# A change to a kernel

A Trainium2 kernel in Tile. Each change is traced through the code before it is run; then its result is given, and at the end why.

## The inputs

From the reference program:

~~~python
D_MODEL = 1024
BATCH = 1
SEQ = 512
DEPTH = 2
N_A_LAYERS = DEPTH // 2
N_B_LAYERS = DEPTH - N_A_LAYERS
N_HEADS = 16
HEAD_DIM = 64
N_KV_GROUPS = 4
HEADS_PER_GROUP = N_HEADS // N_KV_GROUPS
D_FF = 4 * D_MODEL
CONV_WIDTH = 3
CMP_BLOCK = 32
CMP_STRIDE = 16
SEL_BLOCK = 64
SEL_TOP_N = 16
WINDOW = 512
PHI_HIDDEN = 256
N_BUCKETS = 32
MAX_DISTANCE = 128
Q_BLOCK = 128
EPS = 1e-6
NEG_INF = -1e30
FORCED_SCORE = 1e9
kernel_name = "yoco_shortconv_nsa_hybrid"
_drawn_inputs = setup_inputs
def setup_inputs(seed: int = 0) -> dict:
    key = jax.random.key(seed)
    ks = jax.random.split(key, 22)
    f32 = jnp.float32
    D, H, G, dh = D_MODEL, N_HEADS, N_KV_GROUPS, HEAD_DIM
    def nrm(k, shape, scale):
        return jax.random.normal(k, shape, f32) * scale
    return {
        "x": nrm(ks[0], (BATCH, SEQ, D), 1.0),
        "rel_bias": nrm(ks[1], (N_BUCKETS, H), 0.5),
        "norm_mix": 1.0 + nrm(ks[2], (DEPTH, D), 0.1),
        "norm_mlp": 1.0 + nrm(ks[3], (DEPTH, D), 0.1),
        "mlp_w1": nrm(ks[4], (DEPTH, D, D_FF), D ** -0.5),
        "mlp_w2": nrm(ks[5], (DEPTH, D_FF, D), 0.5 * D_FF ** -0.5),
        "a_w_in": nrm(ks[6], (N_A_LAYERS, D, 3 * D), D ** -0.5),
        "a_conv_w": nrm(ks[7], (N_A_LAYERS, CONV_WIDTH, D), CONV_WIDTH ** -0.5),
        "a_w_out": nrm(ks[8], (N_A_LAYERS, D, D), D ** -0.5),
        "kv_norm": 1.0 + nrm(ks[9], (D,), 0.1),
        "w_kv": nrm(ks[10], (D, 6 * G * dh), D ** -0.5),
        "cmp_pe_k": nrm(ks[11], (CMP_BLOCK, dh), 0.1),
        "cmp_pe_v": nrm(ks[12], (CMP_BLOCK, dh), 0.1),
        "phi_k_w1": nrm(ks[13], (CMP_BLOCK * dh, PHI_HIDDEN), (CMP_BLOCK * dh) ** -0.5),
        "phi_k_w2": nrm(ks[14], (PHI_HIDDEN, dh), PHI_HIDDEN ** -0.5),
        "phi_v_w1": nrm(ks[15], (CMP_BLOCK * dh, PHI_HIDDEN), (CMP_BLOCK * dh) ** -0.5),
        "phi_v_w2": nrm(ks[16], (PHI_HIDDEN, dh), PHI_HIDDEN ** -0.5),
        "b_w_qg": nrm(ks[17], (N_B_LAYERS, D, H * dh + 3 * H), D ** -0.5),
        "b_w_o": nrm(ks[18], (N_B_LAYERS, H * dh, D), (H * dh) ** -0.5),
        "final_norm": 1.0 + nrm(ks[19], (D,), 0.1),
    }
def setup_inputs(seed=0):
    import zlib
    import numpy as np
    out = dict(_drawn_inputs(seed))
    spreads = {}
    factors = {'kv_norm': 3.348, 'cmp_pe_k': 8.0, 'cmp_pe_v': 3.63}
    for name, (base, spread) in spreads.items():
        noise = np.random.default_rng([zlib.crc32(name.encode()), seed]).standard_normal(out[name].shape)
        drawn = base * np.exp(spread * noise) if base else spread * noise
        out[name] = __import__('jax').numpy.asarray(drawn.astype(out[name].dtype))
    for name, factor in factors.items():
        out[name] = (out[name] * factor).astype(out[name].dtype)
    return out
~~~

## The kernel

This version passes the check below. Parts that the changes do not touch are left out, as marked.

~~~python
import math
from contextlib import ExitStack
import numpy as np
import concourse.bass as bass
import concourse.tile as tile
from concourse import mybir
from concourse._compat import with_exitstack
F32 = mybir.dt.float32
F16 = mybir.dt.float16
AF = mybir.ActivationFunctionType
OP = mybir.AluOpType
PSUM = bass.MemoryType.PSUM
DRAM = bass.MemoryType.DRAM
S, D, F, H, G, DH = 512, 1024, 4096, 16, 4, 64
EPS = 1e-6
SW = 256.0
SW2 = 1024.0
SX = 4.0
SY = 16.0
SR = 16.0
SQ = 64.0
SK = 4.0
SP = 1024.0
SV = 16.0
SO = 16.0
SL = SQ * SK
NEG = -1e30 * SL
PAD = 143
EXT = PAD + S
TW = 528
def onehot_buckets():
    dist = np.arange(S).astype(np.int32)
    logd = np.log(np.maximum(dist, 1).astype(np.float32) / np.float32(16))
    large = 16 + (logd / np.float32(math.log(128 / 16)) * np.float32(16)).astype(np.int32)
    b = np.where(dist < 16, dist, np.minimum(large, 31))
    return (np.arange(32)[:, None] == b[None, :]).astype(np.float32)
@with_exitstack
def body(ctx, tc, x, rel_bias, norm_mix, norm_mlp, mlp_w1, mlp_w2, a_w_in, a_conv_w, a_w_out,
         kv_norm, w_kv, cmp_pe_k, cmp_pe_v, phi_k_w1, phi_k_w2, phi_v_w1, phi_v_w2,
         b_w_qg, b_w_o, final_norm, ident_c, onehot_c, out):
    nc = tc.nc
    PE, ACT, DVE, POOL = nc.tensor, nc.scalar, nc.vector, nc.gpsimd
    pool = lambda name, **k: tc.tile_pool(name=name, bufs=1, **k)
# ... lines 44 to 46 left out
    psum = ctx.enter_context(pool("psum", space=PSUM))
    dram = ctx.enter_context(pool("dram", space=DRAM))
    turn = [0]
    def bank(tag, shape=(128, 512)):
        n = {"a": 2, "b": 2, "c": 2, "d": 1, "e": 1}[tag]
        return psum.tile(list(shape), F32, name=tag, bufs=n)
    def acc():
        turn[0] += 1
        return bank("aabbcc"[turn[0] % 6])
    pieces = []
    def cols(w, c0, n, scale, k0=0, kn=8):
        pieces.append((w[k0 * 128:(k0 + kn) * 128, c0:c0 + n].rearrange("(c p) n -> p c n", p=128),
                       (kn, n), scale))
    def up_pair(w, m):
        v = w.rearrange("(c p) (j m n) -> p c j m n", p=128, j=2, n=128)
        for k in (0, 4):
            pieces.append((v[:, k:k + 4, :, m, :], (4, 256), SW))
    def down_blocks(w, p, half):
        v = w.rearrange("(j c p) n -> c p j n", j=2, p=128)
        for c in range(8 * half, 8 * half + 8, 2):
            pieces.append(([v[c + k, :, :, p * 256:(p + 1) * 256] for k in range(2)], None, SW2))
    def mlp_pieces(layer):
        for half in range(2):
            for p in range(8 * half, 8 * half + 8):
                up_pair(mlp_w1[layer], p)
            for p in range(4):
                down_blocks(mlp_w2[layer], p, half)
    def block(w, c0, scale=SW, k0=0, kn=8):
        for k in range(k0, k0 + kn, 4):
            cols(w, c0, 256, scale, k, 4)
# ... lines 77 to 79 left out
    for p in range(1, 4):
        for part in (1, 2, 0):
            block(a_w_in[0], part * D + p * 256)
    for p in range(4):
        block(a_w_out[0], p * 256)
    mlp_pieces(0)
    block(w_kv, 512)
    block(b_w_qg[0], 0)
    cols(b_w_qg[0], 1024, 48, SW)
    block(w_kv, 768)
    block(b_w_qg[0], 256)
    block(w_kv, 1024)
    block(w_kv, 1280)
    block(b_w_qg[0], 512)
    block(w_kv, 0)
    block(phi_k_w1, 0, SW, 0, 16)
    cols(phi_k_w2, 0, 64, SW, 0, 2)
    block(w_kv, 256)
    block(phi_v_w1, 0, SW, 0, 16)
    cols(phi_v_w2, 0, 64, SW, 0, 2)
    block(b_w_qg[0], 768)
    for g in range(0, 4, 2):
        for p in range(4):
            cols(b_w_o[0], p * 256, 256, SW, 2 * g, 4)
    mlp_pieces(1)
    NS, NW, AHEAD, PIECE = 3, 4, 2, 1024
    NS2, NW2, AHEAD2, PIECE2 = 3, 4, 3, 2048
    W_SUMS = ((OP.add, 4, 0, 2), (OP.subtract, 5, 4, 1), (OP.subtract, 6, 1, 0), (OP.subtract, 7, 3, 5))
    R_SUMS = ((OP.subtract, 4, 0, 1), (OP.subtract, 5, 2, 4), (OP.subtract, 6, 2, 0), (OP.subtract, 7, 3, 5))
    PRODUCTS = ((1, 1), (3, 3), (5, 5), (6, 6), (4, 4), (7, 2), (2, 7))
    staged, ready = {}, {}
    pos = {"dma": 0, "cv": 0, "use": 0}
    def blocked(i):
        return pieces[i][1] is None
    def load_piece():
        i = pos["dma"]
        if i >= len(pieces):
            return
        src, shape, _ = pieces[i]
        if shape is None:
            t = wk[0].tile([128, PIECE2], F32, name="wst2", bufs=NS2)
            for k, u in enumerate(src):
                nc.sync.dma_start(t[:, k * PIECE:k * PIECE + 512].rearrange("p (j n) -> p j n", j=2), u)
        else:
            t = wpool.tile([128, PIECE], F32, name="wst", bufs=NS)
            a, n = shape
            v = t[:, :a * n].rearrange("p (a n) -> p a n", a=a)
            if len(src.shape) == 4:
                v = v.rearrange("p a (j n) -> p a j n", j=2)
                for j in range(2):
                    nc.sync.dma_start(v[:, :, j], src[:, :, j])
            else:
                nc.sync.dma_start(v, src)
        staged[i] = t
        pos["dma"] += 1
    def convert_piece(step=1024):
        i = pos["cv"]
        if i >= len(pieces):
            return
        _, shape, sc = pieces[i]
        t = staged.pop(i)
        pos["cv"] += 1
        if shape is None:
# ... lines 143 to 145 left out
            hi, lo = (wk[0].tile([128, 2, 7, 128], F16, name=n, bufs=NW2) for n in ("whi2", "wlo2"))
# ... lines 147 to 150 left out
        else:
            a, n = shape
            hi = wpool.tile([128, PIECE], F16, name="whi", bufs=NW)
            lo = wpool.tile([128, PIECE], F16, name="wlo", bufs=NW)
            for s in range(0, a * n, step):
                e = min(s + step, a * n)
                w = t[:, s:e]
                ACT.activation(hi[:, s:e], w, AF.Copy, scale=sc)
                DVE.scalar_tensor_tensor(lo[:, s:e], w, sc, hi[:, s:e], op0=OP.mult, op1=OP.subtract)
                yield
            r = lambda w: w[:, :a * n].rearrange("p (a n) -> p a n", a=a)
            ready[i] = (r(hi), r(lo))
        while pos["dma"] < len(pieces):
# ... lines 164 to 167 left out
    def next_piece():
        i = pos["use"]
        pos["use"] += 1
        while i not in ready:
            for _ in convert_piece():
                pass
        return ready.pop(i)
    def ahead():
        while pos["cv"] < len(pieces) and pos["cv"] < pos["use"] + (AHEAD2 if blocked(pos["cv"]) else AHEAD):
            yield from convert_piece()
    def drain(gen):
        for _ in gen:
            pass
    first = tc.tile_pool(name="first", bufs=1)
    wk = [first.__enter__()]
    ones = const.tile([128, 1], F32, name="ones")
    DVE.memset(ones, 1.0)
    zero = const.tile([128, 1], F32, name="zero")
    DVE.memset(zero, 0.0)
    eps = const.tile([128, 1], F32, name="eps")
    DVE.memset(eps, EPS)
    idle = wk[0].tile([128, S], F16, name="idle")
    DVE.memset(idle, 0.0)
    def keep_busy(n):
        for _ in range(n):
            PE.matmul(bank("c"), idle[:, 0:128], idle, start=True, stop=True)
    keep_busy(7)
    warm = const.tile([128, 1], F32, name="warm")
    ACT.activation(warm, ones, AF.Square)
    ident = const.tile([128, 128], F32, name="ident")
    nc.sync.dma_start(ident, ident_c)
    vec_in = wk[0].tile([64, 128], F32, name="vec_in")
# ... lines 200 to 204 left out
    xt4 = wk[0].tile([128, 4, D], F32, name="xt")
    xt = [xt4[:, t] for t in range(4)]
    x4 = x[0].rearrange("(t p) d -> p t d", p=128)
    def load_x(c0, c1):
        hs = slice(c0 * 128, c1 * 128)
        nc.sync.dma_start(xt4[:, :, hs], x4[:, :, hs])
# ... lines 211 to 217 left out
    onehot = wk[0].tile([32, S], F32, name="onehot")
    nc.gpsimd.dma_start(onehot, onehot_c)
    relb = wk[0].tile([32, H], F32, name="relb")
    nc.gpsimd.dma_start(relb, rel_bias)
    pe_in = wk[0].tile([16, 2, 128], F32, name="pe_in")
    nc.gpsimd.dma_start(pe_in[:, 0], cmp_pe_k.rearrange("(c r) d -> c (r d)", r=2))
    nc.gpsimd.dma_start(pe_in[:, 1], cmp_pe_v.rearrange("(c r) d -> c (r d)", r=2))
    X = const.tile([128, 8, S], F32, name="X")
    vec = const.tile([128, 64], F32, name="vec")
# ... lines 227 to 231 left out
    def new_split(p, name, bufs=1):
        return tuple(p.tile([128, 8, S], F16, name=name + e, bufs=bufs) for e in "hl")
    def split_gain(dst, c, src, gname):
        g = vec[:, gain[gname] + c:gain[gname] + c + 1]
        hi = ACT.activation(dst[0][:, c], src, AF.Copy, scale=g)
        DVE.scalar_tensor_tensor(dst[1][:, c], src, g, dst[0][:, c], op0=OP.mult, op1=OP.subtract)
        return hi
    def rstd_of(ss):
        n = ss.shape[1]
        r = work.tile([128, n], F32, name="rs_r", bufs=2)
        ACT.activation(r, ss, AF.Sqrt, bias=eps, scale=1.0 / D)
        a = work.tile([128, n], F32, name="rs_a", bufs=2)
        DVE.tensor_scalar(a, ss, -0.5 / D, -0.5 * EPS, op0=OP.mult, op1=OP.add)
        DVE.reciprocal(r, r)
        t = work.tile([128, n], F32, name="rs_t", bufs=2)
        DVE.tensor_tensor(t, r, r, op=OP.mult)
        DVE.tensor_tensor(t, t, a, op=OP.mult)
        DVE.scalar_tensor_tensor(r, t, 1.5, r, op0=OP.add, op1=OP.mult)
        return r
    def broadcast_rows(r):
        p = bank("e")
        for t in range(4):
            PE.transpose(p[:, t * 128:(t + 1) * 128], r[:, t:t + 1].to_broadcast([128, 128]), ident)
        return p
    def row_tile(p, scale):
        t = work.tile([128, S], F32, name="rb", bufs=3)
        ACT.activation(t, p, AF.Copy, scale=scale)
        return t
    class SumSq:
        def __init__(self):
            self.acc = work.tile([128, S], F32, name="ssacc", bufs=1)
            self.n = 0
        def add(self, src):
            if self.n == 0:
                ACT.activation(self.acc, src, AF.Square)
            else:
                q = work.tile([128, S], F32, name="sq", bufs=1)
                ACT.activation(q, src, AF.Square)
                DVE.tensor_tensor(self.acc, self.acc, q, op=OP.add)
            self.n += 1
        def rstd(self):
            p = bank("d")
            for t in range(4):
                PE.matmul(p[:, t:t + 1], self.acc[:, t * 128:(t + 1) * 128], ones, start=True, stop=True)
            self.r = rstd_of(p[:, 0:4])
    def mm3(ps, w, xs, start, stop):
        PE.matmul(ps, w[0], xs[0], start=start, stop=False)
        PE.matmul(ps, w[0], xs[1], start=False, stop=False)
        PE.matmul(ps, w[1], xs[0], start=False, stop=stop)
    def pair(xs, ps, kn=8, mid=None):
        for c in range(kn):
            if c % 4 == 0:
                if c:
                    drain(ahead())
                w = next_piece()
            if c == 5 and mid:
                mid()
            for m in range(2):
                mm3(ps[m], [u[:, c % 4, m * 128:(m + 1) * 128] for u in w], [u[:, c] for u in xs],
                    c == 0, c == kn - 1)
    def ftile(name, bufs=2, n=S):
        return wk[0].tile([128, n], F32, name=name, bufs=bufs)
    def split_to(hi, lo, src, scale=1.0):
        ACT.activation(hi, src, AF.Copy, scale=scale)
        if scale == 1.0:
            DVE.tensor_tensor(lo, src, hi, op=OP.subtract)
        else:
            DVE.scalar_tensor_tensor(lo, src, scale, hi, op0=OP.mult, op1=OP.subtract)
    xs = new_split(wk[0], "x0")
    def x_chunk(c):
        p = bank("de"[c % 2])
        for t in range(4):
            last = PE.transpose(p[:, t * 128:(t + 1) * 128], xt[t][:, c * 128:(c + 1) * 128], ident)
        if c == 0:
            with tc.issue_after(last.ins):
                keep_busy(5)
        hi = split_gain(xs, c, p, "mix0")
        DVE.tensor_copy(X[:, c], p)
        return hi
    def x_rstd():
        ss0 = work.tile([128, 4], F32, name="ss0")
        for t in range(4):
            junk = wk[0].tile([128, D], F32, name="junk", bufs=1)
            ACT.activation(junk, xt[t], AF.Square, accum_out=ss0[:, t:t + 1])
        return rstd_of(ss0)
    ys = new_split(wk[0], "y")
    for p in range(4):
# ... lines 319 to 322 left out
            def first_pairs(dst, w, c):
                part = 1 if dst is pc else 2 if dst is pu else 0
                for m in range(2):
                    mm3(dst[m], [u[:, part, m * 128:(m + 1) * 128] for u in w], [u[:, c] for u in xs],
                        c == 0, c == 7)
# ... lines 328 to 344 left out
        if p == 1:
            ext = wk[0].tile([H, EXT], F32, name="ext")
# ... lines 347 to 350 left out
            ext_d = dram.tile([H, EXT], F32, name="ext_d")
            nc.scalar.dma_start(ext_d, ext)
            pet = const.tile([128, 2, 16], F32, name="pet")
# ... lines 354 to 390 left out
    def residual_in(ps, ch, scale):
        DVE.scalar_tensor_tensor(X[:, ch], ps, scale, X[:, ch], op0=OP.mult, op1=OP.add)
# ... lines 393 to 406 left out
    def mlp_up(xs, ss, rh, half, rb):
        turn[0] = 1
        for p in range(8):
# ... lines 410 to 416 left out
            t = wk[0].tile([128, 2, S], F32, name="ml_t", bufs=1)
            for m in range(2):
                DVE.scalar_tensor_tensor(t[:, m], ph[m], 0.0, rb, op0=OP.max, op1=OP.mult)
            z = wk[0].tile([128, 8, 256], F32, name="ml_z", bufs=2)
# ... lines 421 to 426 left out
    def combine(p, acc7, done):
# ... lines 428 to 431 left out
        both = X[:, 2 * p:2 * p + 2, n2]
        def stt(o, ps, y):
            DVE.scalar_tensor_tensor(o, ps, sc, y, op0=OP.mult, op1=OP.add)
        p1 = wk[0].tile([128, 256], F32, name="dn_p", bufs=1)
        ACT.activation(p1, P1, AF.Copy, scale=sc)
        wv = wk[0].tile([128, 2, 256], F32, name="dn_w", bufs=1)
# ... lines 438 to 440 left out
        E = DVE
# ... lines 442 to 446 left out
        E.tensor_tensor(both, both, wv, op=OP.add)
# ... lines 448 to 450 left out
        if done:
            yield from done(p)
    def mlp_down(rh, done, mid=None, last=None):
        post = iter(())
        for p in range(4):
            bk = [bank(g) for g in ("aabb" if p % 2 == 0 else "ccde")]
            acc7 = [bk[i // 2][:, (i % 2) * 256:(i % 2) * 256 + 256] for i in range(7)]
            def product(i, c, w):
                a, b = PRODUCTS[i]
                wh, wl = (u[:, a - 1] for u in w)
                xh, xl = (u[:, c, b - 1] for u in rh)
                other = i % 2 == 1
                PE.matmul(acc7[i], wh, xh, start=c == 0 and not other, stop=False, skip_group_check=other)
                PE.matmul(acc7[i], wh, xl, start=False, stop=False, skip_group_check=other)
                PE.matmul(acc7[i], wl, xh, start=False, stop=c == 7, skip_group_check=other)
# ... lines 466 to 486 left out
    def first_half(hp, xs, ss):
        rh = tuple(hp.tile([128, 8, 7, 256], F16, name=n) for n in ("rh", "rl"))
        rb = mlp_up(xs, ss, rh, 0, None)
        mlp_down(rh, None)
        mlp_up(xs, ss, rh, 1, rb)
        return rh
# ... lines 493 to 498 left out
        def done_a(p):
            for m in range(2):
                ss.add(X[:, 2 * p + m])
            for m in range(2):
                yield
                split_gain(xkv, 2 * p + m, X[:, 2 * p + m], "kv")
        mlp_down(rh, done_a)
    with pool("attn") as ap:
# ... lines 507 to 510 left out
        KD = ap.tile([128, 2, 2, G, S], F16, name="KD")
        VT = ap.tile([128, 4, 2, 512], F16, name="VT")
        GT = ap.tile([128, 4, 48], F32, name="GT")
        KC = ap.tile([128, 2, G, 32], F16, name="KC")
        VC = ap.tile([128, 2, G, 4, 64], F16, name="VC")
        Qs = {}
        TG, TC = {}, {}
        any_ = const.tile([128, 1], F32, name="any")
        DVE.memset(any_, 1.0)
        DVE.memset(any_[0:31], 0.0)
        hmask = const.tile([128, 4], F32, name="hmask")
# ... lines 522 to 525 left out
        def load_T(g):
            t = ap.tile([128, 4, TW], F32, name="T", bufs=2)
            nc.scalar.dma_start(t, bass.AP(tensor=ext_d.tensor, offset=ext_d.offset + 4 * g * EXT,
                                           ap=[[1, 128], [EXT, 4], [1, TW]]))
            TG[g] = t
            if g % 2 == 0:
                TC[g // 2] = ap.tile([128, 2, 4, 32], F32, name="Tc", bufs=2)
            DVE.tensor_copy(TC[g // 2][:, g % 2], t[:, :, 0:512:16])
        load_T(0)
        rbk = rbq = rtok = None
        def rows_after_first():
            nonlocal rbk, rbq, rtok
            r = ss.r
            pr = broadcast_rows(r)
            rbk = row_tile(pr, SK / (SW * SX))
            rbq = row_tile(pr, SQ / 8.0 / (SW * SX))
            rtok = ap.tile([128, 2, 4], F32, name="rtok")
            DVE.tensor_scalar(rtok[:, 0], r, SV / (SW * SX), None, op0=OP.mult)
            DVE.tensor_scalar(rtok[:, 1], r, 1.0 / (SW * SX), None, op0=OP.mult)
        def scaled(ps, rb):
            t = ftile("at_s", 3)
            DVE.tensor_tensor(t, ps, rb, op=OP.mult)
            return t
        lead_in = [True]
        oturn = [0]
        def obank():
            oturn[0] += 1
            return bank("de"[oturn[0] % 2])
        def abank():
            return acc() if lead_in[0] else bank("a")
# ... lines 556 to 571 left out
        def ahead_fine():
            while pos["cv"] < min(pos["use"] + AHEAD, len(pieces)):
                yield from convert_piece(512)
        def keys(br):
            po = yield from gated_pair(xkv, ss.rstd if rbk is None else None)
            if rbk is None:
                rows_after_first()
            for m in range(2):
                t = scaled(po[m], rbk)
                for s in range(2):
                    g, r = 2 * m + s, slice(64 * s, 64 * s + 64)
                    o = slice(64 - 64 * s, 128 - 64 * s)
                    ACT.activation(KD[r, br, 0, g], t[r], AF.Copy)
                    ACT.activation(KD[o, br, 0, g], t[r], AF.Copy)
                    DVE.tensor_tensor(KD[r, br, 1, g], t[r], KD[r, br, 0, g], op=OP.subtract)
                    DVE.tensor_tensor(KD[o, br, 1, g], t[r], KD[r, br, 0, g], op=OP.subtract)
                yield
        def values(br):
            ws = [next_piece(), next_piece()]
            cv = ahead_fine()
            b0, b1 = abank(), abank()
            ps = [b0[:, 0:256], b0[:, 256:512], b1[:, 0:256], b1[:, 256:512]]
            for t in range(4):
                for c in range(8):
                    lx = [u[:, c, t * 128:(t + 1) * 128] for u in xkv]
                    w = ws[c // 4]
                    PE.matmul(ps[t], lx[0], w[0][:, c % 4], start=c == 0, stop=False)
                    PE.matmul(ps[t], lx[0], w[1][:, c % 4], start=False, stop=False)
                    PE.matmul(ps[t], lx[1], w[0][:, c % 4], start=False, stop=c == 7)
                    next(cv, None)
                    yield 0.33
            drain(cv)
            for t in range(4):
                hi = VT[:, t, 0, br * 256:br * 256 + 256]
                lo = VT[:, t, 1, br * 256:br * 256 + 256]
                ACT.activation(hi, ps[t], AF.Copy, scale=rtok[:, 0, t:t + 1])
                DVE.scalar_tensor_tensor(lo, ps[t], rtok[:, 0, t:t + 1], hi, op0=OP.mult, op1=OP.subtract)
            yield
        def gates():
            w = next_piece()
            pg = abank()
            for t in range(4):
                for c in range(8):
                    lx = [u[:, c, t * 128:(t + 1) * 128] for u in xq]
                    o = pg[:, t * 48:(t + 1) * 48]
                    PE.matmul(o, lx[0], w[0][:, c], start=c == 0, stop=False)
                    PE.matmul(o, lx[0], w[1][:, c], start=False, stop=False)
                    PE.matmul(o, lx[1], w[0][:, c], start=False, stop=c == 7)
                yield
            for t in range(4):
                ACT.activation(GT[:, t], pg[:, t * 48:(t + 1) * 48], AF.Sigmoid, bias=zero, scale=rtok[:, 1, t:t + 1])
            DVE.tensor_scalar(GT, GT, SO / (SP * SV), None, op0=OP.mult)
            gc = GT[:, 0].rearrange("p (h b) -> p h b", b=3)[:, :, 0]
            DVE.tensor_scalar(gc, gc, any_, None, op0=OP.mult)
            yield
        def queries(g):
            po = yield from gated_pair(xq)
            q = ap.tile([128, 4, S], F16, name="Q", bufs=4)
            for m in range(2):
                t = scaled(po[m], rbq)
                for s in range(2):
                    h, r = 2 * m + s, slice(64 * s, 64 * s + 64)
                    o = slice(64 - 64 * s, 128 - 64 * s)
                    ACT.activation(q[r, h], t[r], AF.Copy)
                    POOL.tensor_tensor(q[o, h], t[r], q[r, h], op=OP.subtract)
                yield
            Qs[g] = q
        def raw(which):
            po = yield from gated_pair(xkv)
            kr = ap.tile([128, 2, 8, S], F16, name="big", bufs=1)
            DVE.memset(kr[:, :, 4], 0.0)
            DVE.memset(kr[64:128, :, 0:4, S - 1:S], 0.0)
            for half in range(2):
                at = slice(half, S, 64)
                split_to(kr[:, 0, 4, at], kr[:, 1, 4, at], pet[:, which, 8 * half:8 * half + 8], SK)
            for m in range(2):
                t = ftile("at_s", 3)
                by_stride = lambda a: a.rearrange("p (b r) -> p r b", r=16)
                DVE.tensor_tensor(t.rearrange("p (r b) -> p r b", r=16), by_stride(po[m]), by_stride(rbk),
                                  op=OP.mult)
                hl = ap.tile([128, 4, S], F16, name="kr_hl", bufs=1)[:, 0:2]
                split_to(hl[:, 0], hl[:, 1], t)
                for s in range(2):
                    g, r = 2 * m + s, slice(64 * s, 64 * s + 64)
                    nc.sync.dma_start(kr[0:64, :, g, :], hl[r])
                    nc.sync.dma_start(kr[64:128, :, g, 0:S - 32], hl[r, :, 32:S])
                    nc.sync.dma_start(kr[64:128, :, g, S - 32:S - 1], hl[r, :, 1:32])
                yield
            KRs[which] = kr
        KRs = {}
        def phi(which):
            kr = KRs[which]
            ph = [bank("a"), bank("a")]
            for quarter in range(4):
                w = next_piece()
                cv = ahead_fine()
                for c in range(4):
                    cc = 4 * quarter + c
                    at = 64 * (cc % 8) + cc // 8
                    rhs = [kr[:, hl, 0:5, at:at + 31] for hl in range(2)]
                    for m in range(2):
                        o = ph[m][:, 0:155].rearrange("p (g j) -> p g j", g=5)
                        mm3(o, [u[:, c, m * 128:(m + 1) * 128] for u in w], rhs, cc == 0, cc == 15)
                        next(cv, None)
                    yield 0.42
                drain(cv)
            hs = ap.tile([128, 2, 2, G, 32], F16, name="phi_h", bufs=1)
            DVE.memset(hs[:, :, :, :, 31:32], 0.0)
            for m in range(2):
                bias = ap.tile([128, 2], F32, name="phi_b", bufs=2)
                ACT.activation(bias[:, 0:1], ph[m][:, 124:125], AF.Copy)
                ACT.activation(bias[:, 1:2], ph[m][:, 124:125], AF.Copy, scale=0.5 / (SW * SK))
                t = ap.tile([128, G, 31], F32, name="phi_t", bufs=2)
                v = ph[m][:, 0:124].rearrange("p (g j) -> p g j", g=4)
                ACT.activation(t, v, AF.Tanh, bias=bias[:, 1:2], scale=0.5 / (SW * SK))
                ACT.activation(t, t, AF.Identity, bias=ones)
                DVE.scalar_tensor_tensor(t, v, bias[:, 0:1], t, op0=OP.add, op1=OP.mult)
                split_to(hs[:, m, 0, :, 0:31], hs[:, m, 1, :, 0:31], t, 0.5 * SR / (SW * SK))
            for _ in range(4):
                yield
            w = next_piece()
            if which == 0:
                pk = bank("c")
                w2 = [ap.tile([128, 2, 2, 64], F16, name=f"phi_w2{i}") for i in range(2)]
                for i in range(2):
                    for d in range(2):
                        DVE.tensor_copy(w2[i][:, :, d], w[i])
                for m in range(2):
                    mm3(pk[:, 0:128], [u[:, m].rearrange("p a b -> p (a b)") for u in w2],
                        [hs[:, m, i].rearrange("p g j -> p (g j)") for i in range(2)], m == 0, m == 1)
                split_to(KC[:, 0], KC[:, 1], pk[:, 0:128].rearrange("p (g j) -> p g j", g=4), SK / (SR * SW))
                yield
            else:
                pv = bank("c")
                hd = ap.tile([128, 4, S], F16, name="kr_hl", bufs=1).rearrange(
                    "p (m i) (g h n) -> p m i g h n", m=2, g=G, h=4)
                for m in range(2):
                    for i in range(2):
                        DVE.tensor_copy(hd[:, m, i], hs[:, m, i][:, :, None, :].to_broadcast([128, G, 4, 32]))
                for g in range(4):
                    o = pv[:, g * 64:(g + 1) * 64]
                    for m in range(2):
                        lh = [hd[:, m, i, g].rearrange("p h n -> p (h n)") for i in range(2)]
                        PE.matmul(o, lh[0], w[0][:, m], start=m == 0, stop=False)
                        PE.matmul(o, lh[0], w[1][:, m], start=False, stop=False)
                        PE.matmul(o, lh[1], w[0][:, m], start=False, stop=m == 1)
                for g in range(4):
                    t = ftile("at_s", 3)[:, 0:256].rearrange("p (h d) -> p h d", h=4)
                    DVE.tensor_tensor(t, pv[:, None, g * 64:(g + 1) * 64].to_broadcast([128, 4, 64]),
                                      hmask[:, :, None].to_broadcast([128, 4, 64]), op=OP.mult)
                    split_to(VC[:, 0, g], VC[:, 1, g], t)
                yield
            drain(ahead())
        done = set()
        oT = {}
        ss2 = SumSq()
        xm = None
        def out_proj(g):
            for p in range(4):
# ... lines 731 to 733 left out
                for c in range(4):
                    for m in range(2):
                        mm3(po[m], [u[:, c, m * 128:(m + 1) * 128] for u in w], [u[:, 2 * g + c] for u in ot],
                            c == 0, c == 3)
                        next(cv, None)
                        yield 0.65
                for m in range(2):
# ... lines 741 to 746 left out
                drain(cv)
        def marked(name, gen):
            yield from gen
            done.add(name)
        for k in (keys(0), marked("q0", queries(0)), gates()):
            drain(k)
        lead_in[0] = False
        og, parts, keep = {}, {}, {}
        def add_parts(g, n, qb, src, scale):
            if (g // 2, qb) not in og:
                og[g // 2, qb] = ap.tile([128, 2, 256], F32, name="o", bufs=6)
            dst = og[g // 2, qb][:, g % 2:g % 2 + n].rearrange("p g (h d) -> p (g h) d", d=64)
            nb, nh = src.shape[1], src.shape[2]
            was = [parts.get((g + i, qb), 0) for i in range(n)]
            assert n == 1 or len({w > 0 for w in was}) == 1
            for i in range(n):
                parts[g + i, qb] = was[i] + 1
            flat = lambda u: u.rearrange("p b h d -> p (b h) d")
            sc = scale[:, :, None].to_broadcast([128, nb * nh, 64])
            if not was[0] and nb == 1:
                DVE.tensor_tensor(dst, flat(src), sc, op=OP.mult)
                return
            t = ap.tile([128, 512], F32, name="o_t", bufs=1)[:, 0:nb * nh * 64].rearrange(
                "p (b h d) -> p b h d", b=nb, d=64)
            DVE.tensor_tensor(flat(t), flat(src), sc, op=OP.mult)
            if not was[0]:
                POOL.tensor_tensor(dst, t[:, 0], t[:, 1], op=OP.add)
            else:
                for b in range(nb):
                    POOL.tensor_tensor(dst, dst, t[:, b], op=OP.add)
        def all_parts(g):
            return 3 if g < 2 else 2
        def finish(g, n, qb):
            nonlocal ot
            if ot is None:
                o16 = ap.tile([128, 2, 8, S], F16, name="big", bufs=1)
                ot = (o16[:, 0], o16[:, 1])
            p = bank("c")
            for j in range(n):
                for i in range(2):
                    PE.transpose(p[:, (2 * j + i) * 128:(2 * j + i + 1) * 128],
                                 og[g // 2, qb][:, (g + j) % 2, i * 128:(i + 1) * 128], ident)
            d = [u[:, 2 * g:2 * (g + n), qb * 128:(qb + 1) * 128] for u in ot]
            split_to(d[0], d[1], p[:, 0:n * 256].rearrange("p (i q) -> p i q", i=2 * n))
            for j in range(n):
                finished[g + j] += 1
            if finished[0] == finished[1] == 4:
                done.add("o1")
        finished = [0] * 4
        class Full:
            def __init__(self, g, qb, br, heads):
                self.g, self.qb, self.br, self.heads = g, qb, br, heads
                self.nb = qb + 1
                self.nk = 128 * self.nb
                self.w = self.nk * len(heads)
            def need(self):
                return [f"q{self.g}"] + (["k1"] if self.br else [])
            def need3(self):
                return [f"v{self.br}"]
            def key(self):
                return (self.g, self.qb, self.br if self.g < 2 else None)
            def st0(self):
                g, qb, br, nk = self.g, self.qb, self.br, self.nk
                if self.key() not in keep:
                    keep[self.key()] = [None, ap.tile([128, 8], F32, name="l", bufs=6)]
                l = keep[self.key()][1]
                s = bank("b")
                for j, h in enumerate(self.heads):
                    q = Qs[g][:, h, qb * 128:(qb + 1) * 128]
                    o = s[:, j * nk:(j + 1) * nk]
                    PE.matmul(o, q, KD[:, br, 0, g, :nk], start=True, stop=False)
                    PE.matmul(o, q, KD[:, br, 1, g, :nk], start=False, stop=True)
                lg = ftile("at_s", 3)
                mn = ap.tile([128, 4], F32, name="at_m", bufs=3)
                self.p = ftile("at_p", 3)
                lo = 128 * qb + PAD
                for j, h in enumerate(self.heads):
                    w = slice(j * nk, (j + 1) * nk)
                    DVE.tensor_tensor_reduce(lg[:, w], s[:, w], TG[g][:, h, lo:lo - nk:-1], -1.0 / SL, 3e38,
                                             OP.add, OP.min, mn[:, j:j + 1])
                    ACT.activation(self.p[:, w], lg[:, w], AF.Exp, bias=mn[:, j:j + 1], scale=-1.0,
                                   accum_out=l[:, br * 4 + h:br * 4 + h + 1])
            def st1(self):
                pt = bank("c")
                for b in range(self.w // 128):
                    PE.transpose(pt[:, b * 128:(b + 1) * 128], self.p[:, b * 128:(b + 1) * 128], ident)
                self.pt = [ap.tile([128, S], F16, name=n, bufs=3)[:, :self.w] for n in ("at_ph", "at_pl")]
                self.ps = pt[:, :self.w]
                ACT.activation(self.pt[0], self.ps, AF.Copy, scale=SP)
            def st2(self):
                DVE.scalar_tensor_tensor(self.pt[1], self.ps, SP, self.pt[0], op0=OP.mult, op1=OP.subtract)
            def st3(self):
# ... lines 839 to 851 left out
                if self.heads[-1] == 3 and (br == 1 or g < 2):
                    b0, nb = (br, 1) if g < 2 else (0, 2)
                    by = lambda u: u.rearrange("p (b h) -> p b h", h=4)
                    rl = ap.tile([128, 8], F32, name="rl", bufs=2)[:, 0:4 * nb]
# ... lines 856 to 863 left out
            def st4(self):
                if self.last:
                    finish(self.g, 1, self.qb)
        class Cmp:
            def __init__(self, gp, qb):
                self.gp, self.qb = gp, qb
                self.n = 8 * qb + 8
            def need(self):
                return [f"q{2 * self.gp}", f"q{2 * self.gp + 1}", "cmp"]
            def need3(self):
                return []
            def st0(self):
                gp, qb, n = self.gp, self.qb, self.n
                s = bank("b")[:, 0:256].rearrange("p (h n) -> p h n", h=8)
                for j in range(8):
                    g, h = 2 * gp + j // 4, j % 4
                    q = Qs[g][:, h, qb * 128:(qb + 1) * 128]
                    PE.matmul(s[:, j, :n], q, KC[:, 0, g, :n], start=True, stop=False)
                    PE.matmul(s[:, j, :n], q, KC[:, 1, g, :n], start=False, stop=True)
                lg = ftile("at_s", 3)[:, 0:256].rearrange("p (h n) -> p h n", h=8)
                i = 8 * qb + 7
                tc_ = TC[gp].rearrange("p g h n -> p (g h) n")
                tv = tc_[:, :, i::-1] if i - n < 0 else tc_[:, :, i:i - n:-1]
                DVE.tensor_tensor(lg[:, :, :n], s[:, :, :n], tv, op=OP.add)
                mx = ap.tile([128, 8], F32, name="c_m", bufs=2)
                DVE.tensor_reduce(mx, lg[:, :, :n], axis=mybir.AxisListType.X, op=OP.max)
                DVE.tensor_tensor(lg[:, :, :n], lg[:, :, :n], mx[:, :, None].to_broadcast([128, 8, n]),
                                  op=OP.subtract)
                self.p = ftile("at_p", 3)[:, 0:256].rearrange("p (h n) -> p h n", h=8)
                if n < 32:
                    POOL.memset(self.p[:, :, n:], 0.0)
                ACT.activation(self.p[:, :, :n], lg[:, :, :n], AF.Exp, bias=zero, scale=1.0 / SL)
                self.l = ap.tile([128, 8], F32, name="c_l", bufs=4)
                DVE.tensor_reduce(self.l, self.p[:, :, :n], axis=mybir.AxisListType.X, op=OP.add)
            def st1(self):
                pt = bank("c")
                for j in range(2):
                    PE.transpose(pt[:, j * 128:(j + 1) * 128],
                                 self.p[:, 4 * j:4 * j + 4].rearrange("p h n -> p (h n)"), ident)
                self.pt = [ap.tile([128, S], F16, name=n, bufs=3)[:, 0:256] for n in ("at_ph", "at_pl")]
                self.ps = pt[:, 0:256]
                ACT.activation(self.pt[0], self.ps, AF.Copy, scale=SP)
            def st2(self):
                DVE.scalar_tensor_tensor(self.pt[1], self.ps, SP, self.pt[0], op0=OP.mult, op1=OP.subtract)
            def st3(self):
# ... lines 909 to 917 left out
                rl = ap.tile([128, 8], F32, name="rlc", bufs=2)
# ... lines 919 to 922 left out
                gs = [2 * gp, 2 * gp + 1]
                if len({parts.get((g, qb), 0) > 0 for g in gs}) == 1:
                    add_parts(2 * gp, 2, qb, src, rl)
                else:
                    for j, g in enumerate(gs):
                        add_parts(g, 1, qb, src[:, :, 4 * j:4 * j + 4], rl[:, 4 * j:4 * j + 4])
                self.last = [g for g in gs if parts[g, qb] == all_parts(g)]
            def st4(self):
                if self.last:
                    finish(self.last[0], len(self.last), self.qb)
        def heads_of(qb):
            n = max(1, 4 >> qb) if qb < 2 else 1
            return [tuple(range(h, h + n)) for h in range(0, 4, n)]
        def branch(g, br):
            return [Full(g, qb, br, hs) for qb in range(4) for hs in heads_of(qb)]
        def both(g, order):
            return [Full(g, qb, br, hs) for qb in order for br in range(2) for hs in heads_of(qb)]
        def mixed(items, extra, start, step):
            r = []
            for i, it in enumerate(items):
                k, m = divmod(i - start, step)
                if i >= start and m == 0 and k < len(extra):
                    r.append(extra[k])
                r.append(it)
            assert len(r) == len(items) + len(extra)
            return r
        A = branch(0, 0) + branch(1, 0) + branch(0, 1) + branch(1, 1)
        B = mixed(both(2, (0, 1, 2, 3)), [Cmp(0, qb) for qb in range(4)], 10, 3)
        C = mixed(both(3, (3, 2, 1, 0)), [Cmp(1, qb) for qb in (3, 2, 1, 0)], 4, 4)
        items = A + B + C
        at_item = {len(A) - 7: lambda: load_T(2), len(A) + 1: lambda: load_T(3)}
        load_T(1)
        def background():
            yield from marked("v0", values(0))
            yield from marked("q1", queries(1))
            yield from marked("k1", keys(1))
            yield from marked("v1", values(1))
            yield from marked("q2", queries(2))
            yield from raw(0)
            yield from phi(0)
            yield from raw(1)
            yield from marked("cmp", phi(1))
            yield from marked("q3", queries(3))
            while "o1" not in done:
                yield "wait"
            yield from out_proj(0)
        bg = background()
        def ensure(names):
            for k in names:
                while k not in done:
                    if next(bg, "end") in ("wait", "end"):
                        raise RuntimeError(k)
        lead = {1: 2, 2: 3, 3: 4, 4: 6}
        credit = 0.0
        for i in range(len(items) + 6):
            if i < len(items):
                ensure(items[i].need())
                at_item.get(i, lambda: None)()
                items[i].st0()
            credit += 1.25 if "q3" not in done else 0.9
            while credit > 0.0:
                u = next(bg, "end")
                if u in ("wait", "end"):
                    credit = 0.0
                else:
                    credit -= u or 0.1
            for s in (1, 2, 3, 4):
                j = i - lead[s]
                if 0 <= j < len(items):
                    if s == 3:
                        ensure(items[j].need3())
                    getattr(items[j], f"st{s}")()
        for _ in bg:
            pass
        lead_in[0] = True
# ... lines 998 to 1001 left out
    with pool("hidden_b") as hp:
        wk[0] = hp
        rh = first_half(hp, xs, ss)
        xt = [work.tile([128, 2, D], F32, name=n) for n in ("xsh", "xsl")]
        xt = [xt[t // 2][:, t % 2] for t in range(4)]
        fng = [work.tile([128, S], F32, name="rb", bufs=3) for _ in range(2)]
        for half in range(2):
            nc.gpsimd.dma_start(fng[half], bass.AP(tensor=final_norm.tensor, offset=final_norm.offset + half * S,
                                                   ap=[[0, 128], [1, S]]))
        ssf = work.tile([128, 4, 5], F32, name="ssf")
        DVE.memset(ssf, 0.0)
        def gains(p, n=2):
            return fng[p // 2][:, (p % 2) * 256:(p % 2) * 256 + n * 128]
        def square(v, t, k):
            junk = hp.tile([128, 2, S], F32, name="ml_t", bufs=1)[:, 0, 0:v.shape[1]]
            ACT.activation(junk, v, AF.Square, accum_out=ssf[:, t, k:k + 1])
        def turn_tokens(ps, t, tiles):
            for m, ch in enumerate(tiles):
                PE.transpose(ps[:, m * 128:(m + 1) * 128], X[:, ch, t * 128:(t + 1) * 128], ident)
        def token_major(p, h, tag):
            ps = bank(tag)
            for i in range(2):
                turn_tokens(ps[:, i * 256:(i + 1) * 256], 2 * h + i, (2 * p, 2 * p + 1))
            for i in range(2):
                t = 2 * h + i
                v, o = ps[:, i * 256:(i + 1) * 256], xt[t][:, p * 256:(p + 1) * 256]
                square(v, t, p)
                ACT.activation(o, v, AF.Copy)
                POOL.tensor_tensor(o, o, gains(p), op=OP.mult)
        def mid_b(p):
            if p:
                for h in range(2):
                    token_major(p - 1, h, "a" if p % 2 else "c")
        def done_b(p):
            yield
        def store(h, late=None):
            sst = work.tile([128, 2], F32, name="sst", bufs=2)
            DVE.tensor_reduce(sst, ssf[:, 2 * h:2 * h + 2], axis=mybir.AxisListType.X, op=OP.add)
            r = rstd_of(sst)
            for i in range(2):
# ... lines 1042 to 1050 left out
                DVE.tensor_scalar(b, b, r[:, i:i + 1], None, op0=OP.mult)
                nc.sync.dma_start(out[0, t * 128:(t + 1) * 128, :], xt[t])
        def last_b(acc7, product):
            sc = 1.0 / (SR * SW2)
# ... lines 1055 to 1057 left out
            def stt(o, ps, y):
                DVE.scalar_tensor_tensor(o, ps, sc, y, op0=OP.mult, op1=OP.add)
            p1 = hp.tile([128, 256], F32, name="dn_p", bufs=1)
            wv = hp.tile([128, 2, 256], F32, name="dn_w", bufs=1)
            both = X[:, 6:8, n2]
            product(0)
            ACT.activation(p1, P1, AF.Copy, scale=sc)
# ... lines 1065 to 1098 left out
_INS = ["x", "rel_bias", "norm_mix", "norm_mlp", "mlp_w1", "mlp_w2", "a_w_in", "a_conv_w", "a_w_out",
        "kv_norm", "w_kv", "cmp_pe_k", "cmp_pe_v", "phi_k_w1", "phi_k_w2", "phi_v_w1", "phi_v_w2",
        "b_w_qg", "b_w_o", "final_norm"]
_OUTS = [((1, 512, 1024), "float32")]
def kernel(**inputs):
# ... lines 1104 to 1110 left out
    for name in _INS + list(consts):
# ... lines 1112 to 1114 left out
        args.append(nc.dram_tensor(key, a.shape, _mybir.dt.from_np(a.dtype), kind="ExternalInput").ap())
    for i, (shape, dt) in enumerate(_OUTS):
        args.append(nc.dram_tensor(f"out_{i}_dram", shape, getattr(_mybir.dt, dt), kind="ExternalOutput").ap())
# ... lines 1118 to 1122 left out
~~~

## The check

Each version is built for the chip and then run in the instruction-level simulator with its race detector on. The run must end, and the outputs must be finite and agree with the reference within bounds. A version can fail by a data race, a semaphore race, a deadlock, NaN or inf, wrong values, a read of memory that it has not written, or a refusal by the build. The simulator fills memory that was never written with NaN and refuses most reads of bytes that still belong to an earlier tile. Tile gives a tile its slot at its first write; tiles of one tag take their slots in the order in which the code first writes them, while other ready work may be reordered; a deadlock over slots is found when the kernel is built.

## Change 1, to the kernel above

~~~diff
--- before.py
+++ after.py
@@ -90,8 +90,8 @@
     block(b_w_qg[0], 256)
     block(w_kv, 1024)
     block(w_kv, 1280)
+    block(w_kv, 0)
     block(b_w_qg[0], 512)
-    block(w_kv, 0)
     block(phi_k_w1, 0, SW, 0, 16)
     cols(phi_k_w2, 0, 64, SW, 0, 2)
     block(w_kv, 256)
@@ -649,13 +649,14 @@
                 by_stride = lambda a: a.rearrange("p (b r) -> p r b", r=16)
                 DVE.tensor_tensor(t.rearrange("p (r b) -> p r b", r=16), by_stride(po[m]), by_stride(rbk),
                                   op=OP.mult)
-                hl = ap.tile([128, 4, S], F16, name="kr_hl", bufs=1)[:, 0:2]
+                hl = ap.tile([128, 2, S], F16, name="kr_hl", bufs=2)
                 split_to(hl[:, 0], hl[:, 1], t)
                 for s in range(2):
                     g, r = 2 * m + s, slice(64 * s, 64 * s + 64)
-                    nc.sync.dma_start(kr[0:64, :, g, :], hl[r])
-                    nc.sync.dma_start(kr[64:128, :, g, 0:S - 32], hl[r, :, 32:S])
-                    nc.sync.dma_start(kr[64:128, :, g, S - 32:S - 1], hl[r, :, 1:32])
+                    q = (nc.sync, nc.gpsimd)[s]
+                    q.dma_start(kr[0:64, :, g, :], hl[r])
+                    q.dma_start(kr[64:128, :, g, 0:S - 32], hl[r, :, 32:S])
+                    q.dma_start(kr[64:128, :, g, S - 32:S - 1], hl[r, :, 1:32])
                 yield
             KRs[which] = kr
         KRs = {}
@@ -703,15 +704,15 @@
                 yield
             else:
                 pv = bank("c")
-                hd = ap.tile([128, 4, S], F16, name="kr_hl", bufs=1).rearrange(
-                    "p (m i) (g h n) -> p m i g h n", m=2, g=G, h=4)
+                hd = [ap.tile([128, 2, S], F16, name="kr_hl", bufs=2).rearrange(
+                    "p i (g h n) -> p i g h n", g=G, h=4) for _ in range(2)]
                 for m in range(2):
                     for i in range(2):
-                        DVE.tensor_copy(hd[:, m, i], hs[:, m, i][:, :, None, :].to_broadcast([128, G, 4, 32]))
+                        DVE.tensor_copy(hd[m][:, i], hs[:, m, i][:, :, None, :].to_broadcast([128, G, 4, 32]))
                 for g in range(4):
                     o = pv[:, g * 64:(g + 1) * 64]
                     for m in range(2):
-                        lh = [hd[:, m, i, g].rearrange("p h n -> p (h n)") for i in range(2)]
+                        lh = [hd[m][:, i, g].rearrange("p h n -> p (h n)") for i in range(2)]
                         PE.matmul(o, lh[0], w[0][:, m], start=m == 0, stop=False)
                         PE.matmul(o, lh[0], w[1][:, m], start=False, stop=False)
                         PE.matmul(o, lh[1], w[0][:, m], start=False, stop=m == 1)
@@ -748,7 +749,7 @@
         def marked(name, gen):
             yield from gen
             done.add(name)
-        for k in (keys(0), marked("q0", queries(0)), gates()):
+        for k in (keys(0), marked("q0", queries(0)), gates(), marked("v0", values(0))):
             drain(k)
         lead_in[0] = False
         og, parts, keep = {}, {}, {}
@@ -947,20 +948,21 @@
             assert len(r) == len(items) + len(extra)
             return r
         A = branch(0, 0) + branch(1, 0) + branch(0, 1) + branch(1, 1)
-        B = mixed(both(2, (0, 1, 2, 3)), [Cmp(0, qb) for qb in range(4)], 10, 3)
+        B = mixed(both(2, (0, 1, 2, 3)), [Cmp(0, qb) for qb in range(4)], 14, 2)
         C = mixed(both(3, (3, 2, 1, 0)), [Cmp(1, qb) for qb in (3, 2, 1, 0)], 4, 4)
         items = A + B + C
         at_item = {len(A) - 7: lambda: load_T(2), len(A) + 1: lambda: load_T(3)}
         load_T(1)
         def background():
-            yield from marked("v0", values(0))
             yield from marked("q1", queries(1))
             yield from marked("k1", keys(1))
             yield from marked("v1", values(1))
+            yield from raw(0)
             yield from marked("q2", queries(2))
-            yield from raw(0)
             yield from phi(0)
             yield from raw(1)
+            for _ in range(4):
+                yield "rest"
             yield from marked("cmp", phi(1))
             yield from marked("q3", queries(3))
             while "o1" not in done:
@@ -972,26 +974,31 @@
                 while k not in done:
                     if next(bg, "end") in ("wait", "end"):
                         raise RuntimeError(k)
-        lead = {1: 2, 2: 3, 3: 4, 4: 6}
         credit = 0.0
-        for i in range(len(items) + 6):
-            if i < len(items):
-                ensure(items[i].need())
-                at_item.get(i, lambda: None)()
-                items[i].st0()
-            credit += 1.25 if "q3" not in done else 0.9
-            while credit > 0.0:
-                u = next(bg, "end")
-                if u in ("wait", "end"):
-                    credit = 0.0
-                else:
-                    credit -= u or 0.1
-            for s in (1, 2, 3, 4):
-                j = i - lead[s]
-                if 0 <= j < len(items):
-                    if s == 3:
-                        ensure(items[j].need3())
-                    getattr(items[j], f"st{s}")()
+        with tc.manual_schedule(engines={mybir.EngineType.PE, mybir.EngineType.Activation, mybir.EngineType.DVE}):
+            for i in range(len(items) + 6):
+                def step(n, k):
+                    if 0 <= i - k < len(items):
+                        it = items[i - k]
+                        if n == 3:
+                            ensure(it.need3())
+                        getattr(it, f"st{n}")()
+                if i < len(items):
+                    ensure(items[min(i + 2, len(items) - 1)].need())
+                    ensure(items[i].need())
+                    at_item.get(i, lambda: None)()
+                step(4, 6)
+                step(3, 4)
+                step(1, 2)
+                step(0, 0)
+                step(2, 2)
+                credit += 1.3 if "q3" not in done else 0.85
+                while credit > 0.0:
+                    u = next(bg, "end")
+                    if u in ("wait", "end", "rest"):
+                        credit = 0.0
+                    else:
+                        credit -= u or 0.1
         for _ in bg:
             pass
         lead_in[0] = True
~~~

### Trace

1. The hunks in order:
   - Piece list: `block(w_kv, 0)` moves ahead of `block(b_w_qg[0], 512)`.
   - `raw`: tag `kr_hl` becomes [128,2,S] with 2 slots, and half of the copies into `kr` go on the gpsimd queue.
   - `phi(1)`: `hd` becomes a list of two `kr_hl` tiles.
   - Lead-in: `values(0)` is drained before the items.
   - `B`: `mixed(..., 10, 3)` becomes `mixed(..., 14, 2)`, which moves the `Cmp(0, qb)` items.
   - `background`: v0 leaves, `raw(0)` precedes `queries(2)`, and four `"rest"` yields are added.
   - Main loop: PE, Activation and DVE are under `manual_schedule`. Stage order is 4, 3, 1, 0, 2, st2 has distance 2, needs look two items ahead, and the credits change.

2. Do the weight pieces still match their users? From keys(0), the list gives w_kv 512, qg 0, gates, w_kv 768, qg 256, w_kv 1024, w_kv 1280, w_kv 0, qg 512, phi_k, w_kv 256, phi_v, qg 768. The users run keys(0), q0, gates, v0, q1, k1, v1, raw(0), q2, phi(0), raw(1), phi(1), q3. The two sequences are identical.

3. `kr_hl` bytes: 2 slots × 2·512·2 = 4096 per partition, against 4·512·2 = 4096 before. In `raw`, each m writes one tile and its six DMAs read it. In `phi(1)`, `hd[0]` and `hd[1]` fill the two slots. The view "p i (g h n)" has 4·4·32 = 512 elements, and `hs[:, m, i][:, :, None, :]` broadcasts to [128,4,4,32]. Every slice read is written by the `tensor_copy` loops.

4. Are the gpsimd DMAs legal? They are F16 to F16 with no transpose, between SBUF tiles, with partitions in dim 0. The Trainium skill's DMA page ties only transposing to HWDGE, so a plain copy from GpSimd is allowed. Tile supplies the waits on `kr`, and the three destination areas of a g are disjoint.

5. PSUM tag c (2 banks) in one iteration, as far as these stages are printed: `finish` takes one and consumes it through `split_to`. st1 takes another, and st2 of the same item, `i - 2`, reads it in that same iteration. No c bank is carried over by these stages. Tag b is consumed within st0.

6. SBUF stage tags:
   - `at_p` (3 slots) is written in st0 and read by st1 two iterations later, before the new st0, so at most two are live plus the new one.
   - `at_ph`/`at_pl` (3 slots) are written at distance 2 and read in st3 at distance 4. st3 precedes st1, so 3 slots suffice. The body of st3 is partly left out.
   - T: `load_T(2)` comes at item 37, after branch(0,1) ends at item 32. `load_T(3)` comes at item 45, after branch(1,1) ends at item 43.

7. `big` has one slot: kr(0), kr(1), then `o16` at the first `finish`. Every `finish` requires the Cmp part, since `all_parts` is 3 for g<2 and 2 otherwise, and each Cmp needs "cmp". So `o16` follows phi(1), and this place holds.

8. Moved Cmp items and tag `o`: `og` tiles are made with `ap.tile([128, 2, 256], F32, name="o", bufs=6)`, keyed by (g // 2, qb). For pair 0, the four tiles (0,0) to (0,3) are written during A by the Full items of g = 0 and 1. Each must wait for its third part from `Cmp(0, qb)` and then be read by `finish`. Hence four `o` slots stay taken until those Cmp items pass.

9. Pair 1 in B: `both(2, (0,1,2,3))` gives 2 items for qb 0 (0–1), 4 for qb 1 (2–5), 8 for qb 2 (6–13) and 8 for qb 3 (14–21). For g ≥ 2 the visible condition `self.heads[-1] == 3 and (br == 1 or g < 2)` with `(0, 2)` yields one part, at the last item of each qb: items 1, 5, 13 and 21. That agrees with `all_parts` of 2. The call itself is in unseen lines, but `parts` and `all_parts` fix what it must do. The first three of these writes need slots 5, 6 and then a seventh.

10. Before the change, with start 10 and step 3, Cmp(0,0) is at B position 10 and its st4 at 16. Item 13 is at position 15 and its st3 at 19. Tile (0,0) is therefore released by `finish` before (1,2) is first written, and six slots are enough.

11. After the change, with start 14 and step 2, positions 0–13 are items 0–13. Cmp(0,0) is at 14, the others at 17, 20 and 23. The assert holds with 22 + 4 entries. Item 13's st3 runs at relative iteration 17, Cmp(0,0)'s st3 at 18 and its st4 at 20. At iteration 17, six `o` tiles are live: (0,0), (0,1), (0,2), (0,3), (1,0), (1,1). None of the pair 0 tiles has had its Cmp part.

12. Can the blocked write be passed over? For g = 2 the part has nb = 2, so `add_parts` writes `t` (tag `o_t`, `bufs=1`) on DVE. Then `POOL.tensor_tensor(dst, t[:, 0], t[:, 1], op=OP.add)` is the first write of (1,2). POOL is outside the manual set, so only this add is held at first, waiting for a slot of `o`.

13. Can Cmp(0,0) still release (0,0)? At iteration 18 both g = 0 and g = 1 have `was` = 2, so `add_parts(0, 2, ...)` takes the `t` path: `DVE.tensor_tensor(flat(t), ...)` on a new `o_t` tile. That tag's only slot still belongs to item 13's `t`, whose reader is the held POOL add. So:
    - the POOL add waits for (0,0)'s release;
    - that release waits for Cmp(0,0)'s accumulation and for the transposes in `finish`;
    - the accumulation waits for `o_t`, which waits for the POOL add.

    The cycle is closed. Letting Pool work move does not open it, because tiles of one tag take slots in written order. DVE in program order only tightens it.

14. Remaining places: `ensure` raises only on "wait" or "end", so "rest" passes. `c_l` (4 slots) with Cmp spacing 3 and distance 4 has at most two live. `rtok` is written in `rows_after_first` during keys(0), ahead of the drained `values(0)`.

15. Weighing: the piece order, the `kr_hl` split and the new stage order close. The Cmp shift asks for a seventh `o` tile while six are live, and the single `o_t` slot completes the cycle. It follows from counts and holds on every schedule, so a deadlock over slots found at build time is the forecast.

Verdict before the run: it deadlocks (chance of passing: 4 in 100).

### Result

The version deadlocked.

~~~text
DeadlockException: Deadlock detected!
Tile o_7860 (needed by I-7863, InstTensorTensor from kernel.py::774) is waiting for a slot of tag 'o' (without tag= or offset=, a tile's tag is its name) of pool 'attn' (bufs=6); all of that tag's slots are held by o_5103, o_5186, o_5341, o_5517, o_7186, o_7346.
Tile wst_8414 (needed by I-8415, InstDMACopy from kernel.py::132) is waiting for a slot of tag 'wst' (without tag= or offset=, a tile's tag is its name) of pool 'weights' (bufs=3); all of that tag's slots are held by wst_7651, wst_7695, wst_7846.
Tile o_t_7916 (needed by I-7917, InstTensorTensor from kernel.py::772) is waiting for a slot of tag 'o_t' (without tag= or offset=, a tile's tag is its name) of pool 'attn' (bufs=1); all of that tag's slots are held by o_t_7861.
Tile c_7955 (needed by I-7956, InstMatmult from kernel.py::902) is waiting for a slot of tag 'c' (without tag= or offset=, a tile's tag is its name) of pool 'psum' (bufs=2); all of that tag's slots are held by c_7906, c_7919.
If the tiles on a line above must be live at the same time, raise bufs= for their tag or give some of them another tag.
  line 1125, in kernel: with _tile.TileContext(nc) as tc:
~~~

## Why change 1 failed

Another version passed the same check. Against the failing version:

~~~diff
--- before.py
+++ after.py
@@ -682,7 +682,7 @@
                 bias = ap.tile([128, 2], F32, name="phi_b", bufs=2)
                 ACT.activation(bias[:, 0:1], ph[m][:, 124:125], AF.Copy)
                 ACT.activation(bias[:, 1:2], ph[m][:, 124:125], AF.Copy, scale=0.5 / (SW * SK))
-                t = ap.tile([128, G, 31], F32, name="phi_t", bufs=2)
+                t = ap.tile([128, G, 31], F32, name="phi_t", bufs=1)
                 v = ph[m][:, 0:124].rearrange("p (g j) -> p g j", g=4)
                 ACT.activation(t, v, AF.Tanh, bias=bias[:, 1:2], scale=0.5 / (SW * SK))
                 ACT.activation(t, t, AF.Identity, bias=ones)
@@ -693,7 +693,8 @@
             w = next_piece()
             if which == 0:
                 pk = bank("c")
-                w2 = [ap.tile([128, 2, 2, 64], F16, name=f"phi_w2{i}") for i in range(2)]
+                w2 = [ap.tile([128, S], F16, name=n, bufs=3)[:, 0:256].rearrange("p (m a b) -> p m a b", m=2, a=2)
+                      for n in ("at_ph", "at_pl")]
                 for i in range(2):
                     for d in range(2):
                         DVE.tensor_copy(w2[i][:, :, d], w[i])
@@ -755,7 +756,7 @@
         og, parts, keep = {}, {}, {}
         def add_parts(g, n, qb, src, scale):
             if (g // 2, qb) not in og:
-                og[g // 2, qb] = ap.tile([128, 2, 256], F32, name="o", bufs=6)
+                og[g // 2, qb] = ap.tile([128, 2, 256], F32, name="o", bufs=7)
             dst = og[g // 2, qb][:, g % 2:g % 2 + n].rearrange("p g (h d) -> p (g h) d", d=64)
             nb, nh = src.shape[1], src.shape[2]
             was = [parts.get((g + i, qb), 0) for i in range(n)]
~~~

The diff changes `mixed(..., 10, 3)` to `mixed(..., 14, 2)`, so the `Cmp(0, qb)` items come later in `B`. The pair 0 tiles of tag `o` are freed only by `finish`, and `all_parts` asks 3 parts of g < 2, the third from Cmp. The pair 1 tiles for qb 0 and qb 1 come meanwhile. With `bufs=6`, six are live when the last Full item of g = 2, qb 2 first writes a seventh. The message matches: `o_7860` waits, and six `o` tiles hold the slots.

The waiting instruction is the `POOL.tensor_tensor(dst, t[:, 0], t[:, 1], op=OP.add)`. Its input `t` is likely `o_t_7861`, which holds the only `o_t` slot. `o_t_7916`, likely the multiply for `Cmp(0, 0)`, therefore waits as well, and the `finish` that would free a pair 0 tile cannot run. The waits on `c` and `wst` are likely consequences, since PE, Activation and DVE keep program order there.

The repair's `bufs=7` on `o` removes the wait: the seventh tile gets a slot, the add runs, `o_t` is freed, and `Cmp(0, 0)` and its `finish` follow. This cures the cycle and does not merely silence the check. The other two hunks likely make room: the added `o` slot costs 2·256·4 = 2048 bytes per partition, while dropping one `phi_t` slot and the two `phi_w2` tiles saves 4·31·4 + 2·512 = 1520 before padding.

The rule, slot at first write and tags in written order, comes from the stated check.

On a chip. The build stops while the instructions are being ordered, so no program exists and nothing reaches a chip.

The trace in hindsight. The forecast was right. Steps 11 to 13 decided it: six `o` tiles live at relative iteration 17, the held POOL add, and the single `o_t` slot that closes the cycle. The message names both waits and the same holders by count: four older tiles and two newer ones.

Recounted: item 13 at position 13 has its st3 at 17; `Cmp(0, 0)` at 14 has its st3 at 18 and st4 at 20.

Step 14 is false in one detail, though its bound holds: "`c_l` (4 slots) with Cmp spacing 3". Spacing 3 holds in `B`, but `C` is mixed with step 4, so its Cmp items stand 5 apart; at most two stay live.

Steps 9 and 6 lean on left-out lines of st3. The message's wait on a seventh `o` tile settles the doubt in step 9.

To carry over. When a change moves the items that complete and free accumulator tiles, recount the live tiles of that tag at each first write against `bufs`, and see whether the blocked writer holds a single-slot scratch tile that the freeing item also needs.
